# A change to a kernel

A Trainium2 kernel in raw Bass. Each change is traced through the code before it is run; then its result is given, and at the end why.

## The inputs

From the reference program:

~~~python
D_MODEL = 1024
BATCH = 1
SEQ = 256
DEPTH = 2
HEAD_DIM = 64
MOBA_HEADS = 8
SWA_HEADS = 8
SWA_KV_HEADS = 2
MOBA_WIDTH = MOBA_HEADS * HEAD_DIM
SWA_WIDTH = SWA_HEADS * HEAD_DIM
SWA_KV_WIDTH = SWA_KV_HEADS * HEAD_DIM
MIX_WIDTH = MOBA_WIDTH + SWA_WIDTH
IN_WIDTH = 3 * MOBA_WIDTH + SWA_WIDTH + 2 * SWA_KV_WIDTH
MOBA_BLOCK = 256
MOBA_TOPK = 3
MOBA_Q_CHUNK = 32
SWA_WINDOW = 128
D_FF = -(-8 * D_MODEL // (3 * 256)) * 256
ROPE_THETA = 10000.0
EPS = 1e-6
NEG_INF = -1e30
SPLIT_OFFSETS = [MOBA_WIDTH, 2 * MOBA_WIDTH, 3 * MOBA_WIDTH,
                 3 * MOBA_WIDTH + SWA_WIDTH, 3 * MOBA_WIDTH + SWA_WIDTH + SWA_KV_WIDTH]
kernel_name = "hymba_moba_swa_sink_sandwich_trunk"
_drawn_inputs = setup_inputs
def setup_inputs(seed: int = 0) -> dict:
    key = jax.random.key(seed)
    ks = jax.random.split(key, 16)
    f32 = jnp.float32
    def nrm(k, shape, scale):
        return jax.random.normal(k, shape, f32) * scale
    def gain(k, width):
        return 1.0 + 0.05 * jax.random.normal(k, (DEPTH, width), f32)
    return {
        "x": jax.random.normal(ks[0], (BATCH, SEQ, D_MODEL), f32),
        "w_in": nrm(ks[1], (DEPTH, D_MODEL, IN_WIDTH), D_MODEL ** -0.5),
        "b_in": nrm(ks[2], (DEPTH, IN_WIDTH), 0.02),
        "w_out": nrm(ks[3], (DEPTH, MIX_WIDTH, D_MODEL), MIX_WIDTH ** -0.5),
        "g_attn_pre": gain(ks[4], D_MODEL),
        "g_attn_post": gain(ks[5], D_MODEL),
        "g_moba_out": gain(ks[6], MOBA_WIDTH),
        "g_swa_out": gain(ks[7], SWA_WIDTH),
        "attn_sinks": nrm(ks[8], (DEPTH, SWA_HEADS), 0.5),
        "g_ffn_pre": gain(ks[9], D_MODEL),
        "g_ffn_post": gain(ks[10], D_MODEL),
        "w_gate": nrm(ks[11], (DEPTH, D_MODEL, D_FF), D_MODEL ** -0.5),
        "w_up": nrm(ks[12], (DEPTH, D_MODEL, D_FF), D_MODEL ** -0.5),
        "w_down": nrm(ks[13], (DEPTH, D_FF, D_MODEL), D_FF ** -0.5),
    }
def setup_inputs(seed=0):
    import zlib
    import numpy as np
    out = dict(_drawn_inputs(seed))
    spreads = {}
    factors = {'attn_sinks': 3.348}
    for name, (base, spread) in spreads.items():
        noise = np.random.default_rng([zlib.crc32(name.encode()), seed]).standard_normal(out[name].shape)
        drawn = base * np.exp(spread * noise) if base else spread * noise
        out[name] = __import__('jax').numpy.asarray(drawn.astype(out[name].dtype))
    for name, factor in factors.items():
        out[name] = (out[name] * factor).astype(out[name].dtype)
    return out
~~~

## The kernel

This version passes the check below. Parts that the changes do not touch are left out, as marked.

~~~python
from contextlib import ExitStack
import concourse.bass as bass
from concourse import mybir
F32 = mybir.dt.float32
F32R = mybir.dt.float32r
BF16 = mybir.dt.bfloat16
ACT = mybir.ActivationFunctionType
ALU = mybir.AluOpType
AX = mybir.AxisListType
P = 128
D = 1024
T = 2
SEQ = P * T
HEAD = 64
HEADS = 8
GROUP = HEADS * HEAD
KV = 2 * HEAD
IN = 4 * GROUP + 2 * KV
FF = 2816
BANK = 512
# ... lines 21 to 23 left out
MOBA, SWA = 0, 1
BLOCK = 2048
BLOCKS = [("in", 0, 8, 3 * GROUP + GROUP, 256)]
# ... lines 27 to 29 left out
BLOCKS += [("out", k, 4, col, BANK) for k in (4, 0) for col in (0, BANK)]
FIRST_FFN = len(BLOCKS)
FFN_CHUNKS = -(-FF // BANK)
for c in range(FF // BANK):
    BLOCKS += [(m, k, 4, c * BANK, BANK) for m in ("gate", "up") for k in (0, 4)]
LAST = FFN_CHUNKS - 1
LAST_COLS = FF - LAST * BANK
# ... lines 37 to 72 stand in the diff
def completes(b, t):
    m, k0, nk, col, n = BLOCKS[b]
    if m in ("down", "raw", "sum"):
        return [("down", t, c) for c in range(2)] if k0 + nk == KF else []
    if m == "out":
        return [("out", t, col // BANK)] if k0 == 0 else []
    if k0 + nk < D // P:
# ... lines 80 to 82 left out
class Order:
    def __init__(self, names):
        self.names = list(names)
        self.at = {n: i for i, n in enumerate(self.names)}
        self.n = len(self.names)
        self.said = 0
    def tick(self, name):
        assert self.names[self.said % self.n] == name, (self.names[self.said % self.n], name)
        self.said += 1
    def before(self, L, name):
        return L * self.n + self.at[name]
    def done(self, L, name):
        return L * self.n + self.at[name] + 1
HOLDS = [[] for _ in range(8)]
# ... lines 97 to 123 left out
BANK_OF = {name: b for b in range(8) for name in HOLDS[b]}
def trunk(nc, x_in, b_in, g_attn_pre, g_attn_post, g_moba, g_swa, sinks_in,
          g_ffn_pre, g_ffn_post, w_blocks, cos_in, sin_in, xT_first_in, xT_second_in, out):
    depth = b_in.shape[0]
    with ExitStack() as ctx:
        def sb(name, shape, dt=F32):
            return ctx.enter_context(nc.sbuf_tensor(name, shape, dt))
        def sem(name):
# ... lines 132 to 138 stand in the diff
        gain_a = gains[:, 0:D]
        gain_ffn = gains[:, D:2 * D]
        bias = gain_ffn.rearrange("p (a n) -> p a n", a=2)
        gain_b = sb("gain_b", [P, D])
        work = sb("work", [P, 11, BANK])
# ... lines 144 to 151 left out
        work_row = work[:].rearrange("p a n -> p (a n)")
# ... lines 153 to 160 left out
        with ExitStack() as mixers:
            def mixer_sb(name, shape):
                return mixers.enter_context(nc.sbuf_tensor(name, shape, F32))
# ... lines 164 to 173 stand in the diff
        ident = sb("ident", [P, P])
        masks = sb("masks", [P, 4, P], BF16)
        cos = sb("cos", [P, T, HEAD // 2])
        sin = sb("sin", [P, T, HEAD // 2])
        sinks = sb("sinks", [P, 2, 4])
        neg_max = sb("neg_max", [P, 2, T, 2, 4])
        row_sum = sb("row_sum", [P, 2, T, 2, 4])
# ... lines 181 to 205 left out
        raw_in = [sem(f"raw_in{r}") for r in range(RAW)]
# ... lines 207 to 209 left out
        hi_ready = sem("hi_ready")
        lo_ready = sem("lo_ready")
        block_used = sem("block_used")
        full = [sem(f"full{b}") for b in range(8)]
        drained = [sem(f"drained{b}") for b in range(8)]
        hiT_ready = sem("hiT_ready")
        x_ready = sem("x_ready")
        rows_ready = sem("rows_ready")
# ... lines 218 to 235 left out
        crossed_in = [sem(f"crossed_in{t}") for t in range(T)]
        f_hi_ready = sem("f_hi_ready")
        last_silu_ready = sem("last_silu_ready")
        f_lo_ready = sem("f_lo_ready")
# ... lines 240 to 246 stand in the diff
        joined = sem("joined")
        m1_kept = sem("m1_kept")
# ... lines 249 to 255 stand in the diff
        SQ_Y = Order([(ph, t, c) for ph, t in tiles for c in range(2)])
        groups = [(SWA, 0), (SWA, 1), (MOBA, 0), (MOBA, 1)]
        O_READY, R_O, O_SCALED = (Order(groups) for _ in range(3))
        later = [(1, 1), (2, 0), (2, 1), (3, 0), (3, 1)]
        turns = [(0, 0), (1, 0), (0, 1)] + later
        def turned(L, key):
            return len(turns) * L + turns.index(key) + 1
# ... lines 263 to 270 left out
        def transposed(name):
            if name[0] == "ht":
                return actT, 4 * name[3], 4, name[2]
            return actT, 4 * name[1], 4, name[2]
        def f_blocks(c):
            return min(4, KF - 4 * c)
        def f_count(L, c):
            return L * FFN_CHUNKS + c + 1
        def f_view(c, t):
            return crossed[t][:, 0:f_blocks(c) * P].rearrange("p (i k b) -> p k i b", i=4, b=32)
# ... lines 281 to 297 stand in the diff
            return f_odd(c, t, 1) if c < FAST_CHUNKS and t == 1 else f_view(c, t)
        def sums_of(n):
            return sums[n % SUMS]
        def sums_done(L, n):
            return L * FAST + n + 1
        def early_cols(b, p):
            n = BLOCKS[b][4]
            return slice(EARLY[b][p][0] * n, EARLY[b][p][1] * n)
        def tokens(t):
            return slice(t * P, (t + 1) * P)
        def broadcast(row, width):
            return row.rearrange("(a n) -> a n", a=1).broadcast_to([P, width])
        block = ctx.enter_context(nc.Block())
        @block.sync
        def _(sp):
            def place_free(sem, count):
# ... lines 314 to 325 stand in the diff
                sp.dma_start(bias[:, ci % 2, 0:n], broadcast(b_in[L, col:col + n], n)).then_inc(bias_in[ci % 2], 16)
            def load_sinks(L):
                sp.dma_start(sinks[:].rearrange("p j i -> p (j i)"), broadcast(sinks_in[L], HEADS)
                             ).then_inc(sinks_loaded, 16)
            def projected(L, ci, t):
                name = ("proj", ci, t)
                place_free(drained[BANK_OF[name]], HELD[BANK_OF[name]].done(L, name) + 1)
            def load_part(b, p):
                cols = early_cols(b, p)
                sp.dma_start(raw[:, b, cols], w_blocks[0, b, :, cols]).then_inc(part_in.get((b, p), raw_in[b]), 16)
# ... lines 336 to 350 left out
            for L in range(depth):
                for b in LOADED[RAW + 1:]:
                    load_block(L, b)
                    if b == 6:
                        place_free(rows_ready, ROWS.done(L, (0, 1)))
                        sp.dma_start(gain_a[:, 0:GROUP], broadcast(g_moba[L], GROUP)).then_inc(gain_a_in, 16)
                        sp.dma_start(gain_a[:, GROUP:D], broadcast(g_swa[L], GROUP)).then_inc(gain_a_in, 16)
                        sp.dma_start(gain_b[:], broadcast(g_attn_post[L], D)).then_inc(gain_b_in, 16)
# ... lines 359 to 367 left out
                    if b == 15:
                        projected(L, 4, 1)
                        sp.dma_start(gain_ffn, broadcast(g_ffn_pre[L], D)).then_inc(gain_ffn_in, 16)
                    if b == 24:
                        place_free(x_ready, X_READY.done(L, (0, 1)))
# ... lines 373 to 379 stand in the diff
                    load_sinks(following)
                    for b in range(RAW + 1):
                        load_block(following, b)
            sp.wait_ge(x_ready, X_READY.done(depth - 1, (1, 0)))
            sp.dma_start(out[0, tokens(0), :], x[:, 0, :]).then_inc(out_done, 16)
            for c in range(2):
                sp.wait_ge(half_ready, c + 1)
                cols = slice(c * BANK, (c + 1) * BANK)
                sp.dma_start(out[0, tokens(1), cols], x[:, 1, cols]).then_inc(out_done, 16)
            sp.wait_ge(out_done, 16 * 3)
        @block.gpsimd
        def _(pool):
            for b in range(8):
                pool.sem_inc(drained[b], 1)
            pool.sem_inc(block_used, USED.n)
            for t in range(T):
                for half in range(2):
# ... lines 397 to 399 left out
                    pool.sem_inc(drained[b], 1)
# ... lines 401 to 403 left out
                pool.sem_inc(rows_ready, 1)
# ... lines 405 to 416 left out
            PER_LAYER = 12
            n_step = [0]
            def link(L, ins):
                n_step[0] += 1
                ins.then_inc(pool_step, 1)
                pool.wait_ge(pool_step, n_step[0])
            def rms_x(L, ph, t):
                pool.wait_ge(squares_x, SQ_X.done(L, (ph, t)))
                nc.gpsimd.tensor_tensor(ss_x[:, t:t + 1], ss_x[:, t:t + 1], eps, ALU.add).then_inc(eps_added, 1)
# ... lines 426 to 429 left out
            def rms_y(L, ph, t):
                pool.wait_ge(squares_y, SQ_Y.done(L, (ph, t, 0)))
                add = nc.gpsimd.tensor_tensor(ss_y[:, t, 0:1], ss_y[:, t, 0:1], eps, ALU.add)
                if (L, ph, t) == (depth - 1, 1, 1):
                    add.then_inc(last_eps_ready, 1)
# ... lines 435 to 444 left out
            def rms_o(L, g, t):
                b = BANK_OF["pv", g, t]
                pool.wait_ge(drained[b], HELD[b].done(L, ("pv", g, t)) + 1)
# ... lines 448 to 451 left out
            def exchange(L, c, t):
                pool.wait_ge(squares_ready[t], f_count(L, c))
                if L or c:
                    pool.wait_ge(f_lo_ready, F_PARTS.before(L, (c, t)) - 1)
                if 0 < c <= FAST_CHUNKS:
                    pool.wait_ge(s_added, FAST_CHUNKS * L + c)
                n = 32 * f_blocks(c)
                for i in range(4):
                    for j in range(4):
# ... lines 461 to 487 stand in the diff
            for L in range(depth):
                rms_o(L, SWA, 0)
                rms_o(L, SWA, 1)
                rms_o(L, MOBA, 0)
                rms_o(L, MOBA, 1)
                rms_y(L, 0, 0)
# ... lines 494 to 507 stand in the diff
                if L < depth - 1:
                    rms_x(L + 1, 0, 0)
                rms_y(L, 1, 1)
                if L < depth - 1:
                    rms_x(L + 1, 0, 1)
                assert n_step[0] == (L + 1) * PER_LAYER - 2 * (L == depth - 1), n_step
        @block.scalar
        def _(act):
            def hi(L, b, wait=True):
                m, k0 = BLOCKS[b][0:2]
# ... lines 518 to 525 stand in the diff
                elif completes(last % NB, T - 1):
                    name = completes(last, T - 1)[-1]
                    act.wait_ge(full[BANK_OF[name]], HELD[BANK_OF[name]].done(L, name))
# ... lines 529 to 539 stand in the diff
                nc.scalar.activation(w["h"][:, b, cols], raw[:, b, cols], ACT.Copy
                                     ).then_inc(hi_part.get((b, p), hi_ready), 1)
            def hiT_early(t, k0, k1):
                if k0 == 0:
                    act.wait_ge(xT_in_done[t], 16)
                for k in range(k0, k1):
                    nc.scalar.activation(actT["h"][:, k, tokens(t)], xT[t][:, k, :], ACT.Copy, scale=gT[:, k:k + 1]
                                         ).then_inc(hiT_first[t], 1)
            def after(L, b):
                for c in freed_by(b):
                    hi(L, c)
            def hiT(L, name):
                b = BANK_OF[name]
                dst, k, nk, t = transposed(name)
                act.wait_ge(full[b], HELD[b].done(L, name))
# ... lines 555 to 558 left out
            def hi_f(L, c, t):
                act.wait_ge(crossed_in[t], f_count(L, c))
                nc.scalar.activation(f_part("h", c, t), f_from(c, t), ACT.Copy).then_inc(f_hi_ready, 1)
                F_PARTS.tick((c, t))
            def hi_s(L, c):
                act.wait_ge(s_added, FAST_CHUNKS * L + c + 1)
                nc.scalar.activation(s_tiles("h", c), s_raw.rearrange("p s k n -> p (s k) n"), ACT.Copy
                                     ).then_inc(s_hi_ready, 1)
            def keep_m1(L):
                act.wait_ge(block_used, USED.done(L, FIRST_LATE - 2) + USED.n)
                nc.scalar.activation(m1_sum, products[0][:], ACT.Copy).then_inc(m1_kept, 1)
# ... lines 570 to 574 left out
            def sum_y(L, ph, t, halves=(0, 1)):
                for c in halves:
                    name = ("down" if ph else "out", t, c)
                    b = BANK_OF[name]
                    act.wait_ge(full[b], HELD[b].done(L, name))
# ... lines 580 to 582 left out
            def keep_qk(L, ci, t):
                b = BANK_OF["qk", ci, t]
                act.wait_ge(full[b], HELD[b].done(L, ("qk", ci, t)))
                dst = (kT[SWA], qT[SWA], kT[MOBA], qT[MOBA])[ci]
                n = dst.shape[1]
                nc.scalar.activation(dst[:, :, tokens(t)], bank[b][:, 0:n * P].rearrange("p (i n) -> p i n", i=n),
                                     ACT.Copy).then_inc(drained[b], 1)
            def exps(L, g, r):
                t, pairs = ROUNDS[r]
                keys = P * (t + 1)
                for j in range(2):
                    b = BANK_OF["scores", g, r, j]
                    act.wait_ge(max_ready, MAX.done(L, (g, r, j)))
                    if (g, r) not in ((SWA, 0), (MOBA, 2)):
                        pg, pr = rounds[rounds.index((g, r)) - 1]
                        act.wait_ge(full[4 + j], HELD[4 + j].done(L, ("pt", pg, pr, j)))
# ... lines 599 to 603 left out
                    last.then_inc(drained[b], 1)
            def keep_probsT(L, g, r):
                for j in range(2):
                    b = BANK_OF["pt", g, r, j]
                    act.wait_ge(full[b], HELD[b].done(L, ("pt", g, r, j)))
                    if (g, r) not in ((SWA, 0), (MOBA, 2)):
# ... lines 610 to 612 left out
                        else:
                            act.wait_ge(full[7], HELD[7].done(L, ("pv", pg, ROUNDS[pr][0])))
                    nc.scalar.activation(probsT[g, r][:, j, :], bank[b][:], ACT.Copy).then_inc(drained[b], 1)
# ... lines 616 to 619 left out
            def sum_o(L, g, t):
                b = BANK_OF["pv", g, t]
                act.wait_ge(o_ready, O_READY.done(L, (g, t)))
                nc.scalar.activation(bank[b][:], o[t], ACT.Square, scale=GROUP ** -0.5, accum_out=ss_o[:, t:t + 1]
                                     ).then_inc(drained[b], 1)
            def silus(L, c, t):
# ... lines 626 to 628 left out
                act.wait_ge(full[b], HELD[b].done(L, name))
                if c == 0:
                    act.wait_ge(rstd_x_ready, R_X.done(L, (1, t)))
                else:
                    bu = BANK_OF["up", c - 1, t]
                    act.wait_ge(drained[bu], HELD[bu].done(L, ("up", c - 1, t)) + 1)
                nc.scalar.activation(silu[t][:, 0:n], bank[b][:, 0:n], ACT.Silu, scale=rstd_x[:, t:t + 1]
                                     ).then_inc(drained[b] if c < LAST else last_silu_ready, 1)
# ... lines 637 to 651 left out
            act.wait_ge(full[BANK_OF["proj", 0, 0]], HELD[BANK_OF["proj", 0, 0]].done(0, ("proj", 0, 0)))
            sum_x(0, 0, 1)
            for L in range(depth):
# ... lines 655 to 726 left out
                for c in range(1, FFN_CHUNKS):
# ... lines 728 to 732 left out
                    if c < FFN_CHUNKS - 1:
                        after(L, b + 2)
                        hi_f(L, c - 1, 0)
                        hi_f(L, c - 1, 1)
# ... lines 737 to 751 stand in the diff
                    act.wait_ge(x_ready, X_READY.done(L, (1, 0)))
                    sum_x(L + 1, 0, 0)
                    hiT(L + 1, ("ht", 0, 0, 0))
# ... lines 755 to 758 left out
                if L < depth - 1:
                    hi(L + 1, 3)
                    act.wait_ge(x_ready, X_READY.done(L, (1, 1)))
# ... lines 762 to 768 stand in the diff
                ins.then_inc(dve_step, 1)
                dve.wait_ge(dve_step, n_step[0])
            def lo(L, b):
# ... lines 772 to 784 stand in the diff
            def lo_early(b, p):
                cols = early_cols(b, p)
                if (b, p) in hi_part:
                    dve.wait_ge(hi_part[b, p], 1)
                else:
                    dve.wait_ge(hi_ready, b + 1)
                nc.vector.tensor_tensor(w["l"][:, b, cols], raw[:, b, cols], w["h"][:, b, cols].bitcast(F32),
                                        ALU.subtract).then_inc(lo_part.get((b, p), lo_ready), 1)
# ... lines 793 to 798 left out
            def loT(L, name):
                b = BANK_OF[name]
                dst, k, nk, t = transposed(name)
                dve.wait_ge(hiT_ready, HIT.done(L, name))
                nc.vector.tensor_tensor(dst["l"][:, k:k + nk, tokens(t)],
                                        bank[b][:, 0:nk * P].rearrange("p (k n) -> p k n", k=nk),
                                        dst["h"][:, k:k + nk, tokens(t)].bitcast(F32), ALU.subtract
                                        ).then_inc(drained[b], 1)
            def scale_rows(L, ph, t):
# ... lines 808 to 812 left out
                nc.vector.tensor_tensor(y[t].rearrange("p a n -> p (a n)"), x[:, t, :], gain, ALU.mult
                                        ).then_inc(rows_ready, 1)
                ROWS.tick((ph, t))
            def project(L, ci, t):
# ... lines 817 to 822 left out
                dve.wait_ge(full[b], HELD[b].done(L, ("proj", ci, t)))
                dst = v[MOBA][:, t, :] if ci == 4 else stage
# ... lines 825 to 830 left out
                nc.vector.scalar_tensor_tensor(dst[:, 0:n], bank[b][:, 0:n], rstd_x[:, t:t + 1],
                                               bias[:, ci % 2, 0:n], ALU.mult, ALU.add).then_inc(drained[b], 1)
                if ci < 4:
                    rotate(L, ci, t, n)
            def rotate(L, ci, t, n):
# ... lines 836 to 840 left out
                if (ci, t) in ((2, 1), (3, 0), (3, 1)):
                    past = {(2, 1): (1, 0), (3, 0): (1, 1), (3, 1): (2, 0)}[ci, t]
                    held = BANK_OF[("qk", *past)]
                    dve.wait_ge(full[held], HELD[held].done(L, ("qk", *past)))
                dve.wait_ge(drained[b], HELD[b].done(L, ("proj", ci, t)) + 1)
# ... lines 846 to 853 left out
                dst = roped[ci, t][:, 0:n].rearrange("p (i j d) -> p j i d", j=2, d=HEAD)
                nc.vector.tensor_tensor(dst[:, :, :, 0:half], straight[:, :, :, 0:half], crossed[:, :, :, half:HEAD],
                                        ALU.subtract)
                nc.vector.tensor_tensor(dst[:, :, :, half:HEAD], straight[:, :, :, half:HEAD], crossed[:, :, :, 0:half],
                                        ALU.add).then_inc(rotated, 1)
            def maxima(L, g, r):
# ... lines 860 to 870 left out
                for j in range(2):
                    b = BANK_OF["scores", g, r, j]
                    dve.wait_ge(full[b], HELD[b].done(L, ("scores", g, r, j)))
# ... lines 874 to 885 left out
            def normalise(L, g, t):
                b = BANK_OF["pv", g, t]
                sums = row_sum[:, g, t, :, :].rearrange("p j i -> p (j i)")
                dve.wait_ge(full[b], HELD[b].done(L, ("pv", g, t)))
# ... lines 890 to 905 left out
            def scale_y(L, ph, t):
                for c in range(2):
# ... lines 908 to 916 left out
                    nc.vector.tensor_tensor(y[t][:, c, :], bank[b][:], gain_b[:, c * BANK:(c + 1) * BANK], ALU.mult
                                            ).then_inc(drained[b], 1)
            def update_x(L, ph, t):
                b = BANK_OF["down" if ph else "out", t, 1]
                dve.wait_ge(drained[b], HELD[b].done(L, ("down" if ph else "out", t, 1)) + 1)
                dve.wait_ge(rstd_y_ready, R_Y.done(L, (ph, t)))
                nc.vector.scalar_tensor_tensor(x[:, t, :], y[t].rearrange("p a n -> p (a n)"), rstd_y[:, t:t + 1],
                                               x[:, t, :], ALU.mult, ALU.add).then_inc(x_ready, 1)
                X_READY.tick((ph, t))
            def finish_x():
                name = ("down", 1, 1)
                b = BANK_OF[name]
                dve.wait_ge(drained[b], HELD[b].done(depth - 1, name) + 1)
                dve.wait_ge(rstd_y_ready, R_Y.done(depth - 1, (1, 1)))
                for c in range(2):
                    cols = slice(c * BANK, (c + 1) * BANK)
                    nc.vector.scalar_tensor_tensor(x[:, 1, cols], y[1][:, c, :], rstd_y[:, 1:2], x[:, 1, cols],
                                                   ALU.mult, ALU.add).then_inc(half_ready, 1)
            def swiglu(L, c, t):
# ... lines 936 to 938 left out
                dve.wait_ge(full[b], HELD[b].done(L, name))
                if c < LAST:
                    bg = BANK_OF["gate", c, t]
                    dve.wait_ge(drained[bg], HELD[bg].done(L, ("gate", c, t)) + 1)
                else:
                    dve.wait_ge(last_silu_ready, T * L + t + 1)
                if c:
                    dve.wait_ge(squares_ready[t], f_count(L, c - 1))
                up = bank[b][:, 0:n] if c < LAST else bank[b][:, n:2 * n]
                nc.vector.scalar_tensor_tensor(f[t][:, 0:n], up, rstd_x[:, t:t + 1], silu[t][:, 0:n],
                                               ALU.mult, ALU.mult).then_inc(drained[b], 1)
            def squares_f(L, c, t):
# ... lines 951 to 953 left out
                dve.wait_ge(drained[b], HELD[b].done(L, name) + 1)
                if L or c:
                    dve.wait_ge(crossed_in[t], f_count(L, c) - 1)
# ... lines 957 to 959 left out
            def lo_f(L, c, t):
                dve.wait_ge(f_hi_ready, F_PARTS.done(L, (c, t)))
                nc.vector.tensor_tensor(f_part("l", c, t), f_from(c, t), f_part("h", c, t).bitcast(F32), ALU.subtract
                                        ).then_inc(f_lo_ready, 1)
            def add_s(L, c):
                for t in range(T):
                    dve.wait_ge(crossed_in[t], f_count(L, c))
                if L or c:
                    dve.wait_ge(s_lo_ready, FAST_CHUNKS * L + c)
# ... lines 969 to 971 left out
                nc.vector.tensor_tensor(s3, a11, a21, ALU.subtract)
                link(L, nc.vector.tensor_tensor(s1, a21, a22, ALU.add))
                link(L, nc.vector.tensor_tensor(s2, s1, a11, ALU.subtract))
                nc.vector.tensor_tensor(s4, a12, s2, ALU.subtract).then_inc(s_added, 1)
            def lo_s(L, c):
# ... lines 977 to 982 stand in the diff
            def join_first(L):
                _, m6, m5, _ = products
                dve.wait_ge(m1_kept, L + 1)
                join(L, 0, 0, m1_sum)
                dve.wait_ge(products_full, 3 * L + 1)
                link(L, nc.vector.tensor_tensor(u2, m1_sum, m6[:], ALU.add))
                dve.wait_ge(products_full, 3 * L + 2)
                link(L, nc.vector.tensor_tensor(u4, u2, m5[:], ALU.subtract))
                join(L, 0, 1, u4)
# ... lines 992 to 1013 left out
            for L in range(depth):
# ... lines 1015 to 1094 left out
                swiglu(L, 0, 1)
                after(L, 16)
                squares_f(L, 0, 1)
# ... lines 1098 to 1103 stand in the diff
                    if c < FFN_CHUNKS - 1:
                        if c <= FAST_CHUNKS:
                            add_s(L, c - 1)
                        lo_f(L, c - 1, 0)
                        lo_f(L, c - 1, 1)
                    swiglu(L, c, 0)
                    swiglu(L, c, 1)
                    if c < FFN_CHUNKS - 1:
                        squares_f(L, c, 0)
                    after(L, end)
                    if c < FFN_CHUNKS - 1:
# ... lines 1115 to 1133 stand in the diff
                    dve.wait_ge(x_ready, X_READY.done(L, (1, 0)))
                    scale_rows(L + 1, 0, 0)
                    lo(L + 1, 0)
# ... lines 1137 to 1149 left out
        def _(pe):
            def claim(L, name):
                b = BANK_OF[name]
                HELD[b].tick(name)
                pe.wait_ge(drained[b], HELD[b].before(L, name) + 1)
                return bank[b]
            def landed(L, name):
                b = BANK_OF[name]
                pe.wait_ge(drained[b], HELD[b].done(L, name) + 1)
            def multiply(L, t, b, halves=(0, 1), asks=None, apart=False):
                m, k0, nk, col, n = BLOCKS[b]
                first = b == FIRST_DOWN if m == "down" else k0 == (4 if m == "out" else 0)
                final = completes(b, t)
                if m == "in":
                    names = [("proj", (b + 1) // 2, t)]
                elif m == "down":
                    names = [("down", t, c) for c in range(2)]
                elif m == "out":
                    names = [("out", t, col // BANK)]
                else:
                    names = [(m, col // BANK, t)]
                if halves[0] == 0:
                    if t == 0 if asks is None else asks:
                        pe.wait_ge(lo_ready, L * NB + b + 1)
                    if first:
                        for name in names:
                            claim(L, name)
                if m == "down":
                    left = {s: f_tiles(s, k0 // 4, t)[:, k0 % 4:k0 % 4 + nk, :] for s in "hl"}
# ... lines 1179 to 1185 stand in the diff
                    steps.sort(key=lambda step: names.index(step[3]))
                for at, (k, s, r, name) in enumerate(steps):
                    c = name[2] if m == "down" else 0
                    if apart and at % (len(steps) // 2) == 0:
                        pe.wait_ge(joined, 4 * L + 1 + c)
                    ins = nc.tensor.matmul(bank[BANK_OF[name]][:, 0:n], left[s][:, k, :],
                                           right[r][:, k, c * BANK:c * BANK + n],
                                           start=first and k == 0 and (s, r) == ("h", "h"),
                                           stop=(name in final and k == nk - 1 or halves == (0,) and b == FIRST_LATE
                                                 ) and (s, r) == ("l", "h"), skip_group_check=b >= FIRST_LATE and (b, halves, c) != (FIRST_LATE, (0,), 1))
                    if name in final and k == nk - 1 and (s, r) == ("l", "h"):
                        ins.then_inc(full[BANK_OF[name]], 1)
                if t == T - 1 and halves[-1] == 1 and not final:
                    ins.then_inc(block_used, 1)
                    USED.tick(b)
                return ins
            def product(out_, left, right, first, last):
                for s, r in (("h", "h"), ("h", "l"), ("l", "h")):
                    ins = nc.tensor.matmul(out_[:], left[s], right[r], start=first and (s, r) == ("h", "h"),
                                           stop=last and (s, r) == ("l", "h"))
# ... lines 1206 to 1220 stand in the diff
                product(m1, a11, b11, first, last)
                product(x12, s4, b22, False, last)
                product(x11, a12, b21, False, last).then_inc(block_used, 1)
                USED.tick(b)
                pe.wait_ge(lo_ready, L * NB + b + 2)
                ends = [product(m6, s2, t2, first, last), product(m5, s1, t1, first, last),
                        product(m7, s3, t3, first, last)]
# ... lines 1228 to 1230 left out
                product(x21, a22, t4, False, last).then_inc(block_used, 1)
                USED.tick(b + 1)
            def early(b, t, p, *products, last=False):
                name = ("proj", b, t)
                nk, n = BLOCKS[b][2], BLOCKS[b][4]
                right = {s: w[s][:, b, :].rearrange("p (k n) -> p k n", k=nk) for s in "hl"}
                for s, r in products:
                    if (b, p) in hi_part:
                        pe.wait_ge((lo_part if r == "l" else hi_part)[b, p], 1)
                    else:
                        pe.wait_ge(lo_ready if r == "l" else hi_ready, b + 1)
                    for k in range(*EARLY[b][p]):
                        first = k == 0 and (s, r) == ("h", "h")
# ... lines 1244 to 1254 left out
            def transpose(L, name, src, n):
# ... lines 1256 to 1258 left out
                ins.then_inc(full[BANK_OF[name]], 1)
            def rows(L, ph, t):
                pe.wait_ge(rows_ready, ROWS.done(L, (ph, t)))
# ... lines 1262 to 1286 left out
            def values(L, g, r, j):
# ... lines 1288 to 1296 left out
                for n, i in enumerate(pairs):
                    h = 4 * j + i
                    cols = slice(h * HEAD, (h + 1) * HEAD) if g == MOBA else slice(j * HEAD, (j + 1) * HEAD)
                    for kb in range(blocks):
                        at = (n * blocks + kb) * P
# ... lines 1302 to 1320 left out
            hh, hl, lh = ("h", "h"), ("h", "l"), ("l", "h")
            warm(15)
            for t in range(T):
# ... lines 1324 to 1326 left out
                early(0, t, 3, hh, lh, hl, last=True).then_inc(full[BANK_OF["proj", 0, t]], 1)
# ... lines 1328 to 1334 left out
            early(1, 1, 1, hl).then_inc(block_used, 1)
            USED.tick(1)
            pe.wait_ge(const_ready, 8)
            for L in range(depth):
# ... lines 1339 to 1451 left out
                for c in range(1, FFN_CHUNKS):
                    b = FIRST_FFN + 4 * c
                    for q in range(2 if c == FFN_CHUNKS - 1 else 4):
# ... lines 1455 to 1463 stand in the diff
                f_landed(L, FFN_CHUNKS - 2, 0)
                multiply(L, 0, FIRST_LATE + 1)
                multiply(L, 0, FIRST_LATE + 2)
                f_landed(L, FFN_CHUNKS - 1, 0)
                multiply(L, 0, FIRST_LATE + 3)
# ... lines 1469 to 1477 left out
def kernel(**inputs):
# ... lines 1479 to 1490 left out
    for b, at in enumerate(LOADED):
        m, k, nk, col, n = BLOCKS[at]
# ... lines 1493 to 1500 left out
    gains = arrays["g_attn_pre"][0].reshape(D // P, P).T
# ... lines 1502 to 1509 left out
~~~

## The check

Each version is built for the chip and then run in the instruction-level simulator with its race detector on. The run must end, and the outputs must be finite and agree with the reference within bounds. A version can fail by a data race, a semaphore race, a deadlock, NaN or inf, wrong values, a read of memory that it has not written, or a refusal by the build. The simulator fills memory that was never written with NaN and refuses most reads of bytes that still belong to an earlier tile.

## Change 1, to the kernel above

~~~diff
--- before.py
+++ after.py
@@ -37,36 +37,34 @@
 BLOCKS += [("both", k, 4, LAST * BANK, BANK) for k in (0, 4)]
 FIRST_DOWN = len(BLOCKS)
 KF = FF // P
-FAST = 6
+FAST = 4
 FAST_CHUNKS = FAST // 2
-BLOCKS += [("down", 2 * FAST, 2, 0, D)]
-for k in range(0, 2 * FAST, 2):
-    BLOCKS += [("raw", k, 2, 0, D), ("sum", k, 2, 0, D)]
-BLOCKS += [("down", k, 2, 0, D) for k in range(2 * FAST + 2, KF, 2)]
+RAW_AT = []
+for n in range(FAST):
+    if n < FAST - 1:
+        BLOCKS += [("down", 2 * (FAST + n), 2, 0, D)]
+    RAW_AT += [len(BLOCKS)]
+    BLOCKS += [("raw", 2 * n, 2, 0, D), ("sum", 2 * n, 2, 0, D)]
+FIRST_LATE = len(BLOCKS)
+BLOCKS += [("down", k, 2, 0, D) for k in range(4 * FAST - 2, KF, 2)]
 NB = len(BLOCKS)
-FIRST_RAW = FIRST_DOWN + 1
-FIRST_LATE = FIRST_RAW + 2 * FAST
 LOADED = [b for b in range(NB) if BLOCKS[b][0] != "sum"]
 NL = len(LOADED)
 PROJ_COLS = [(4 * GROUP, 256), (3 * GROUP, BANK), (GROUP, BANK), (0, BANK), (2 * GROUP, BANK)]
 EARLY = {0: ((0, 2), (2, 4), (4, 6), (6, 8)), 1: ((0, 2), (2, 4))}
 RAW = 3
 SLOTS = 4
-SUMS = 3
-SKIP_AT = 26
-assert NB % SLOTS == 0
-def slot(b):
-    return b % SLOTS
+SUMS = 2
+def slot(L, b):
+    return (L * NB + b) % SLOTS
 def before(b):
     return b - SLOTS
-def raw_slot(b):
-    n = LOADED.index(b)
-    return n % RAW if n < SKIP_AT else (n - NL) % RAW
-def raw_before(b):
-    n = LOADED.index(b) - 1
-    while raw_slot(LOADED[n]) != raw_slot(b):
-        n -= 1
-    return LOADED[n]
+def load_count(L, b):
+    return L * NL + LOADED.index(b)
+def raw_slot(L, b):
+    return load_count(L, b) % RAW
+def raw_done(L, b):
+    return (load_count(L, b) // RAW + 1) * 16
 def freed_by(b):
     needs = [max(before(x) for x in range(c + 1)) for c in range(NB)]
     return [c for c in range(NB) if needs[c] == b]
@@ -132,7 +130,7 @@
             return ctx.enter_context(nc.semaphore(name))
         x = sb("x", [P, T, D])
         actT = {s: sb("actT_" + s, [P, D // P, SEQ], F32R) for s in "hl"}
-        fT = {s: sb("fT_" + s, [P, 40, P], F32R) for s in "hl"}
+        fT = {s: sb("fT_" + s, [P, 36, P], F32R) for s in "hl"}
         raw = sb("raw", [P, RAW, BLOCK])
         w = {s: sb("w_" + s, [P, SLOTS, BLOCK], F32R) for s in "hl"}
         gains = sb("gains", [P, 2 * D])
@@ -164,10 +162,8 @@
             v = {MOBA: mixer_sb("v_moba", [P, T, GROUP]), SWA: mixer_sb("v_swa", [P, T, KV])}
             qT = {g: mixer_sb(f"qT_{g}", [P, 4, SEQ]) for g in (MOBA, SWA)}
             kT = {MOBA: mixer_sb("kT_0", [P, 4, SEQ]), SWA: mixer_sb("kT_1", [P, 1, SEQ])}
-        sums_own = sb("sums_own", [P, 2, 2 * BANK])
-        fX = {s: sb("fX_" + s, [P, 10, P], F32R) for s in "hl"}
-        sums = [sums_own[:], gains[:].rearrange("p (a n) -> p a n", a=2),
-                work_row[:, 0:4 * BANK].rearrange("p (a n) -> p a n", a=2)]
+        fX = {s: sb("fX_" + s, [P, 16, P], F32R) for s in "hl"}
+        sums = [gains[:].rearrange("p (a n) -> p a n", a=2), work_row[:, 0:4 * BANK].rearrange("p (a n) -> p a n", a=2)]
         m1_sum = rope_tmp
         u4, u2, u3, u7 = (work[:, q, :] for q in (0, 2, 3, 2))
         s_raw = work_row[:, 0:2 * BANK].rearrange("p (s k n) -> p s k n", s=4, k=2)
@@ -240,7 +236,6 @@
         s_added = sem("s_added")
         s_hi_ready = sem("s_hi_ready")
         s_lo_ready = sem("s_lo_ready")
-        sums_step = sem("sums_step")
         sums_ready = sem("sums_ready")
         products_full = sem("products_full")
         second_begun = sem("second_begun")
@@ -249,7 +244,6 @@
         pool_step = sem("pool_step")
         dve_step = sem("dve_step")
         HELD = [Order(names) for names in HOLDS]
-        RAW_IN = [Order([b for b in LOADED if raw_slot(b) == n]) for n in range(RAW)]
         USED = Order([b for b in range(NB) if not completes(b, T - 1)])
         tiles = [(ph, t) for ph in range(2) for t in range(T)]
         X_READY, ROWS, SQ_X, R_X, R_Y = (Order(tiles) for _ in range(5))
@@ -281,17 +275,16 @@
         def f_odd(c, t, u):
             return crossed[t].rearrange("p (i k u b) -> p u k i b", i=4, u=2, b=32)[:, u]
         def f_tiles(s, c, t):
-            if c < FAST_CHUNKS and t == 0:
-                return fT[s][:, 4 * c:4 * c + 4, :]
-            if c < FAST_CHUNKS - 1:
-                return fT[s][:, 4 * FAST_CHUNKS + 2 * c:, :][:, 0:2, :]
-            if c == FAST_CHUNKS - 1:
-                return fX[s][:, 8:10, :]
+            if c < FAST_CHUNKS:
+                return fT[s][:, 14 * c + 4 * t:14 * c + 4 + 2 * t, :]
             if c == FAST_CHUNKS:
-                return fT[s][:, 32:40, :].rearrange("p (k t) n -> p t k n", t=2)[:, t]
-            return actT[s][:, 4 * (c - 4):4 * (c - 4) + f_blocks(c), tokens(t)]
+                return fT[s][:, 28 + 4 * t:32 + 4 * t, :]
+            if c < LAST:
+                at = 8 * (c - FAST_CHUNKS - 1) + 4 * t
+                return fX[s][:, at:at + 4, :]
+            return actT[s][:, 0:f_blocks(c), tokens(t)]
         def s_tiles(s, c):
-            return fX[s][:, 0:8, :] if c == FAST_CHUNKS - 1 else fT[s][:, 16 + 8 * c:24 + 8 * c, :]
+            return fT[s][:, 14 * c + 6:14 * c + 14, :]
         def f_part(s, c, t):
             return f_tiles(s, c, t).rearrange("p k (i b) -> p k i b", b=32)
         def f_from(c, t):
@@ -314,12 +307,12 @@
                 sp.wait_ge(sem, count)
                 sp.sem_inc(places_free, 1)
             def load_block(L, b, wait=True):
-                r = raw_slot(b)
+                r = raw_slot(L, b)
                 if wait:
-                    past_L, past = (L, raw_before(b)) if raw_before(b) < b else (L - 1, raw_before(b))
-                    place_free(lo_ready, past_L * NB + past + 1)
-                    if BLOCKS[past][0] == "raw":
-                        place_free(sums_ready, sums_done(past_L, BLOCKS[past][1] // 2))
+                    past_L, past = divmod(load_count(L, b) - RAW, NL)
+                    place_free(lo_ready, past_L * NB + LOADED[past] + 1)
+                    if BLOCKS[LOADED[past]][0] == "raw":
+                        place_free(sums_ready, sums_done(past_L, BLOCKS[LOADED[past]][1] // 2))
                 sp.dma_start(raw[:, r, :], w_blocks[L, LOADED.index(b)]).then_inc(raw_in[r], 16)
             def load_bias(L, ci):
                 col, n = PROJ_COLS[ci]
@@ -373,7 +366,7 @@
                         sp.dma_start(gain_b[:], broadcast(g_ffn_post[L], D)).then_inc(gain_b_in, 16)
                 if L < depth - 1:
                     following = L + 1
-                    place_free(rows_ready, ROWS.done(L, (1, 1)))
+                    place_free(lo_ready, L * NB + RAW_AT[2] + 2)
                     sp.dma_start(gain_a, broadcast(g_attn_pre[following], D)).then_inc(gain_a_in, 16)
                     load_bias(following, 0)
                     load_bias(following, 1)
@@ -461,27 +454,6 @@
                         ins = nc.gpsimd.tensor_copy(crossed[t][32 * j:32 * j + 32, i * n:(i + 1) * n],
                                                     squares[t][32 * i:32 * i + 32, j * n:(j + 1) * n])
                 ins.then_inc(crossed_in[t], 1)
-            def add_squares(L, n):
-                b = FIRST_RAW + 2 * n
-                r = raw_slot(b)
-                dst = sums_of(n)
-                b12, b11, b22, b21 = (raw[:, r, q * BANK:(q + 1) * BANK] for q in range(4))
-                pool.wait_ge(raw_in[r], RAW_IN[r].done(L, b) * 16)
-                if n >= SUMS:
-                    pool.wait_ge(lo_ready, L * NB + b + 2 - 2 * SUMS)
-                if n == 2:
-                    pool.wait_ge(s_lo_ready, FAST_CHUNKS * (L + 1))
-                    pool.wait_ge(drained[BANK_OF["both", LAST, 1]],
-                                 HELD[BANK_OF["both", LAST, 1]].done(L, ("both", LAST, 1)) + 1)
-                nc.gpsimd.tensor_tensor(dst[:, 0, :].rearrange("p (a n) -> p a n", a=2),
-                                        raw[:, r, BANK:3 * BANK].rearrange("p (a n) -> p a n", a=2),
-                                        b12.unsqueeze(1).broadcast_to([P, 2, BANK]), ALU.subtract
-                                        ).then_inc(sums_step, 1)
-                pool.wait_ge(sums_step, 2 * (L * FAST + n) + 1)
-                nc.gpsimd.tensor_tensor(dst[:, 1, 0:BANK], dst[:, 0, BANK:2 * BANK], b11, ALU.add).then_inc(sums_step, 1)
-                pool.wait_ge(sums_step, 2 * (L * FAST + n) + 2)
-                nc.gpsimd.tensor_tensor(dst[:, 1, BANK:2 * BANK], b21, dst[:, 1, 0:BANK], ALU.subtract
-                                        ).then_inc(sums_ready, 1)
             pool.wait_ge(const_ready, 8)
             rms_x(0, 0, 0)
             rms_x(0, 0, 1)
@@ -494,14 +466,7 @@
                 rms_x(L, 1, 0)
                 rms_y(L, 0, 1)
                 rms_x(L, 1, 1)
-                for c in range(FFN_CHUNKS - 2):
-                    for t in range(T):
-                        exchange(L, c, t)
-                pool.wait_ge(crossed_in[T - 1], f_count(L, FFN_CHUNKS - 3))
-                for n in range(FAST):
-                    add_squares(L, n)
-                    pool.wait_ge(sums_ready, sums_done(L, n))
-                for c in (FFN_CHUNKS - 2, FFN_CHUNKS - 1):
+                for c in range(FFN_CHUNKS):
                     for t in range(T):
                         exchange(L, c, t)
                 rms_y(L, 1, 0)
@@ -518,8 +483,8 @@
                 if m == "sum":
                     act.wait_ge(sums_ready, sums_done(L, k0 // 2))
                 else:
-                    r = raw_slot(b)
-                    act.wait_ge(raw_in[r], RAW_IN[r].done(L, b) * 16)
+                    r = raw_slot(L, b)
+                    act.wait_ge(raw_in[r], raw_done(L, b))
                 last = before(b)
                 if last < 0 and completes(last % NB, T - 1):
                     pass
@@ -529,11 +494,11 @@
                 elif wait:
                     act.wait_ge(block_used, USED.done(L, last % NB) + (USED.n if last >= 0 else 0))
                 if m == "sum":
-                    nc.scalar.activation(w["h"][:, slot(b), :].rearrange("p (a n) -> p a n", a=2), sums_of(k0 // 2),
+                    nc.scalar.activation(w["h"][:, slot(L, b), :].rearrange("p (a n) -> p a n", a=2), sums_of(k0 // 2),
                                          ACT.Copy).then_inc(hi_ready, 1)
                 else:
                     at = BANK if m == "raw" else 0
-                    nc.scalar.activation(w["h"][:, slot(b), at:], raw[:, r, at:], ACT.Copy).then_inc(hi_ready, 1)
+                    nc.scalar.activation(w["h"][:, slot(L, b), at:], raw[:, r, at:], ACT.Copy).then_inc(hi_ready, 1)
             def hi_early(b, p):
                 cols = early_cols(b, p)
                 act.wait_ge(part_in.get((b, p), raw_in[b]), 16)
@@ -737,15 +702,16 @@
                         if c <= FAST_CHUNKS:
                             hi_s(L, c - 1)
                         after(L, b + 3)
-                for b in range(FIRST_DOWN, NB - 4):
-                    if b == FIRST_LATE - 2:
+                hi_f(L, FFN_CHUNKS - 2, 0)
+                after(L, FIRST_DOWN)
+                hi_f(L, FFN_CHUNKS - 2, 1)
+                for b in range(FIRST_DOWN + 1, NB - 4):
+                    if b == RAW_AT[FAST - 1]:
                         keep_m1(L)
                     after(L, b)
-                    if b == NB - 8:
-                        hi_f(L, FFN_CHUNKS - 2, 0)
-                hi_f(L, FFN_CHUNKS - 2, 1)
-                hi_f(L, FFN_CHUNKS - 1, 0)
-                hi_f(L, FFN_CHUNKS - 1, 1)
+                    if b == RAW_AT[1]:
+                        hi_f(L, FFN_CHUNKS - 1, 0)
+                        hi_f(L, FFN_CHUNKS - 1, 1)
                 sum_y(L, 1, 0)
                 if L < depth - 1:
                     hi(L + 1, 0)
@@ -762,7 +728,7 @@
                     sum_x(L + 1, 0, 1)
         @block.vector
         def _(dve):
-            PER_LAYER = 14 + 2 * FAST_CHUNKS + 4
+            PER_LAYER = 14 + 2 * FAST_CHUNKS + 2 * FAST + 4
             n_step = [0]
             def link(L, ins):
                 n_step[0] += 1
@@ -772,13 +738,13 @@
                 dve.wait_ge(hi_ready, L * NB + b + 1)
                 m, k0 = BLOCKS[b][0:2]
                 if m == "sum":
-                    low, high = (w[s][:, slot(b), :].rearrange("p (a n) -> p a n", a=2) for s in "lh")
+                    low, high = (w[s][:, slot(L, b), :].rearrange("p (a n) -> p a n", a=2) for s in "lh")
                     nc.vector.tensor_tensor(low, sums_of(k0 // 2), high.bitcast(F32), ALU.subtract
                                             ).then_inc(lo_ready, 1)
                 else:
                     at = BANK if m == "raw" else 0
-                    nc.vector.tensor_tensor(w["l"][:, slot(b), at:], raw[:, raw_slot(b), at:],
-                                            w["h"][:, slot(b), at:].bitcast(F32), ALU.subtract).then_inc(lo_ready, 1)
+                    nc.vector.tensor_tensor(w["l"][:, slot(L, b), at:], raw[:, raw_slot(L, b), at:],
+                                            w["h"][:, slot(L, b), at:].bitcast(F32), ALU.subtract).then_inc(lo_ready, 1)
             def after(L, b):
                 for c in freed_by(b):
                     lo(L, c)
@@ -977,6 +943,18 @@
                 dve.wait_ge(s_hi_ready, FAST_CHUNKS * L + c + 1)
                 nc.vector.tensor_tensor(s_tiles("l", c), s_raw.rearrange("p s k n -> p (s k) n"),
                                         s_tiles("h", c).bitcast(F32), ALU.subtract).then_inc(s_lo_ready, 1)
+            def add_squares(L, n):
+                b = RAW_AT[n]
+                r = raw_slot(L, b)
+                dst = sums_of(n)
+                b12, b11, b22, b21 = (raw[:, r, q * BANK:(q + 1) * BANK] for q in range(4))
+                dve.wait_ge(raw_in[r], raw_done(L, b))
+                link(L, nc.vector.tensor_tensor(dst[:, 0, :].rearrange("p (a n) -> p a n", a=2),
+                                                raw[:, r, BANK:3 * BANK].rearrange("p (a n) -> p a n", a=2),
+                                                b12.unsqueeze(1).broadcast_to([P, 2, BANK]), ALU.subtract))
+                link(L, nc.vector.tensor_tensor(dst[:, 1, 0:BANK], dst[:, 0, BANK:2 * BANK], b11, ALU.add))
+                nc.vector.tensor_tensor(dst[:, 1, BANK:2 * BANK], b21, dst[:, 1, 0:BANK], ALU.subtract
+                                        ).then_inc(sums_ready, 1)
             def join(L, t, c, what):
                 x = bank[BANK_OF["down", t, c]]
                 nc.vector.tensor_tensor(x[:], x[:], what, ALU.add).then_inc(joined, 1)
@@ -1098,6 +1076,8 @@
                 for c in range(1, FFN_CHUNKS):
                     b = FIRST_FFN + 4 * c
                     end = b + (1 if c == FFN_CHUNKS - 1 else 3)
+                    if c == FFN_CHUNKS - 1:
+                        add_squares(L, 0)
                     after(L, b)
                     for q in range(b + 1, end):
                         after(L, q)
@@ -1115,19 +1095,29 @@
                         squares_f(L, c, 1)
                     if c <= FAST_CHUNKS:
                         lo_s(L, c - 1)
-                for b in range(FIRST_DOWN, NB - 7):
-                    after(L, b)
+                first, second, third, fourth = RAW_AT
+                add_squares(L, 1)
                 lo_f(L, FFN_CHUNKS - 2, 0)
                 squares_f(L, FFN_CHUNKS - 1, 0)
-                join_first(L)
-                after(L, NB - 7)
-                after(L, NB - 6)
+                after(L, FIRST_DOWN)
                 lo_f(L, FFN_CHUNKS - 2, 1)
                 squares_f(L, FFN_CHUNKS - 1, 1)
-                after(L, NB - 5)
+                after(L, first)
+                add_squares(L, 2)
+                after(L, first + 1)
+                after(L, first + 2)
+                after(L, second)
+                add_squares(L, 3)
                 lo_f(L, FFN_CHUNKS - 1, 0)
+                lo_f(L, FFN_CHUNKS - 1, 1)
+                after(L, second + 1)
+                after(L, second + 2)
+                after(L, third)
+                after(L, third + 1)
+                join_first(L)
+                after(L, fourth)
+                after(L, fourth + 1)
                 join_second(L)
-                lo_f(L, FFN_CHUNKS - 1, 1)
                 scale_y(L, 1, 0)
                 update_x(L, 1, 0)
                 if L < depth - 1:
@@ -1179,7 +1169,7 @@
                 else:
                     left = {s: actT[s][:, k0:k0 + nk, tokens(t)] for s in "hl"}
                 n = min(n, BANK)
-                right = {s: w[s][:, slot(b), :].rearrange("p (k n) -> p k n", k=nk) for s in "hl"}
+                right = {s: w[s][:, slot(L, b), :].rearrange("p (k n) -> p k n", k=nk) for s in "hl"}
                 steps = [(k, s, r, name) for k in range(halves[0] * nk // 2, (halves[-1] + 1) * nk // 2)
                          for s, r in (("h", "h"), ("h", "l"), ("l", "h")) for name in names]
                 if final or apart:
@@ -1206,15 +1196,15 @@
                 return ins
             def squares(L, n):
                 c, k = n // 2, n % 2
-                b = FIRST_RAW + 2 * n
+                b = RAW_AT[n]
                 first, last = n == 0, n == FAST - 1
                 m1, m6, m5, m7 = products
                 x11, x12, x21 = (bank[BANK_OF["down", t, q]] for t, q in ((0, 0), (0, 1), (1, 0)))
                 a11, a12 = ({s: f_tiles(s, c, 0)[:, 2 * k + u, :] for s in "hl"} for u in range(2))
                 a22 = {s: f_tiles(s, c, 1)[:, k, :] for s in "hl"}
                 s1, s3, s2, s4 = ({s: s_tiles(s, c)[:, 2 * q + k, :] for s in "hl"} for q in range(4))
-                b11, b22, b21 = ({s: w[s][:, slot(b), q * BANK:(q + 1) * BANK] for s in "hl"} for q in range(1, 4))
-                t1, t3, t2, t4 = ({s: w[s][:, slot(b + 1), q * BANK:(q + 1) * BANK] for s in "hl"} for q in range(4))
+                b11, b22, b21 = ({s: w[s][:, slot(L, b), q * BANK:(q + 1) * BANK] for s in "hl"} for q in range(1, 4))
+                t1, t3, t2, t4 = ({s: w[s][:, slot(L, b + 1), q * BANK:(q + 1) * BANK] for s in "hl"} for q in range(4))
                 pe.wait_ge(f_lo_ready, F_PARTS.done(L, (c, 1)))
                 pe.wait_ge(s_lo_ready, FAST_CHUNKS * L + c + 1)
                 pe.wait_ge(lo_ready, L * NB + b + 1)
@@ -1455,9 +1445,10 @@
                         multiply(L, 0, b + q)
                         multiply(L, 1, b + q)
                 f_landed(L, FFN_CHUNKS - 3, T - 1)
-                multiply(L, 0, FIRST_DOWN)
-                multiply(L, 1, FIRST_DOWN)
                 for n in range(FAST):
+                    if n < FAST - 1:
+                        multiply(L, 0, RAW_AT[n] - 1)
+                        multiply(L, 1, RAW_AT[n] - 1)
                     squares(L, n)
                 multiply(L, 1, FIRST_LATE, (0,), asks=True).then_inc(second_begun, 1)
                 multiply(L, 0, FIRST_LATE, asks=False, apart=True)
~~~

### Trace

1. The diff, hunk by hunk.
 - Block table: `FAST` 6→4, one "down" block before each of the first three raw pairs, `SUMS` 3→2, `slot` and `raw_slot` now take `L`.
 - `fT` 40→36 tiles.
 - `sums_own` is removed and `fX` goes 10→16 tiles. `sums` is now `gains` and `work_row`.
 - `sums_step` and `RAW_IN` are removed.
 - `f_tiles` and `s_tiles` are laid out anew.
 - `load_block` waits are rewritten. The gain reload now waits on `lo_ready`.
 - `add_squares` moves from Pool to DVE, and Pool exchanges run straight through.
 - ACT, DVE and PE tails are reordered. `PER_LAYER` grows by `2 * FAST`.

2. Block numbers. There are 9 "in" and 4 "out" blocks, so `FIRST_FFN` = 13. Adding 20 gate/up and 2 "both" blocks gives `FIRST_DOWN` = 35. Then come 35 down k8, 36/37 raw/sum, 38 down k10, 39/40, 41 down k12, 42/43 and 44/45. `FIRST_LATE` = 46, and 46..49 carry k 14, 16, 18, 20. K tiles 0..21 are covered once. `NB` = 50 and `NL` = 46. Layer 1 block 0 has slot 50%4 = 2, and its `before` is layer 0 block 46, also slot 2. The rotating slot agrees with `before(b)`.

3. Do raw slots count correctly? Block 39 has load index 38, slot 2, and `raw_done` = (12+1)*16 = 208. Layer 1 block 0 has count 46, slot 1, past count 43 (block 47). Counts per slot rise by one per load. A reload waits for `lo_ready`, and for `sums_ready` when the predecessor is raw, so each raw buffer has one load in flight.

4. Can the new DVE order hang?
 - `add_squares(L, 0)` needs raw 36, already read by `lo(36)` in `after(L, 32)`.
 - `add_squares(L, 1)` needs load index 38, which waits for `lo(35)`.
 - `add_squares(L, 2)` needs index 40, behind `lo(38)`.
 - `add_squares(L, 3)` needs index 41, behind `lo(39)` and sum 1.

 All of these come earlier in DVE order. ACT does `hi_f(4,0)`, hi 39, `hi_f(4,1)`, hi 40..43, `hi_f(5,*)`, hi 44..47, then `keep_m1`. hi 39 needs block 35 used. hi 43 needs block 39 used, which PE posts after `lo(39)`. `keep_m1` waits for block 44, whose `lo` precedes `join_first`. No cycle appears in the printed lines.

5. Exchange for chunk 4, t=0 waits for `F_PARTS.before(L, (4, 0)) - 1`, so `lo_f(3,0)` is done. Chunk 5 needs `squares_f(5,0)` and `lo_f(4,0)`, both before the DVE's `lo_f(5,0)`. Pool no longer waits on sums, and this chain advances.

6. Are sums overwritten early? Sum 0 (gains) is last read by `lo(37)`, and `add_squares(L, 2)` follows it on DVE; `lo` had waited for `hi`. Sum 1 (work) ends at `lo(40)`, before `add_squares(L, 3)`. Writing `u4` in `join_first` follows `lo(45)`. The gain reload waits for L*50+44, which is `lo(43)`, the last gains reader. The DVE links number 2 per call times 4, matching `2 * FAST`. Those links also cover read-after-write between the dependent Vector additions, which the Trainium skill's Vector engine page says the drain alone does not make safe.

7. f tiles. c=0 holds 0..3, 4..5, and s 6..13. c=1 holds 14..27. c=2 holds 28..35 of 36. c=3 and c=4 fill `fX` 0..15. c=5 uses `actT` tiles 0..1, written by `hi_f(5,*)` after hi 39 waited for block 35, so PE has finished block 33. The indices fit.

8. Where does `fX` lie? It is allocated after `with ExitStack() as mixers` has closed, so it reuses that memory. The mixer bytes per partition are:
 - `v_moba` 2·512·4 = 4096
 - `v_swa` 1024
 - two `qT` of 4·256·4 = 4096 each
 - `kT_0` 4096
 - `kT_1` 1024

 The total is 18432. The old tensors were `sums_own` 2·1024·4 = 8192 plus `fX` 2·10·512 = 10240, exactly 18432. The new `fX` is 2·16·512 = 16384. The hole is 2048 bytes short of filled.

9. What takes the remaining 2048 bytes? The next allocations are `ident` 512, `masks` 4·128·2 = 1024, `cos` 2·32·4 = 256 and `sin` 256. These sum to 2048. With freed space reused in order, `ident` starts at offset 16384 from the mixer base. `kT_0` spans 13312..17408 and `kT_1` spans 17408..18432, in dictionary order. So `ident` and the first half of `masks` lie on the last head pair of `kT_0`. The rest of `masks`, with `cos` and `sin`, lies on `kT_1`. The constants are live throughout both layers, unlike `fX`, which is live only in the FFN.

10. Is anything ordering those accesses? `keep_qk(L, 0, 1)` has ACT write `kT[SWA][:, :, tokens(1)]`, offsets 17920..18432, all of `cos` and `sin`. It waits only for `full[b]` of its transpose. DVE's `rotate` for later `ci` reads `cos` and `sin`. Its printed waits concern its own projection bank and, for (2,1), (3,0) and (3,1), a past `full`; none waits directly for an ACT `keep_qk`. (Some of `rotate` is left out.) Likewise, `keep_qk(L, 2, 0)` writes over `ident` while PE's later transposes read it, and PE's `claim` concerns PSUM banks only. Even where accesses are ordered, `masks` and the rotary tables would be garbage, and layer 1 would use them again.

11. Could the overlap be absent? Only if the allocator declined to reuse the remainder of the freed region. The old exact equality of 18432 argues that the region is reused and had to be filled. The left-out lines do not stand between `fX` and `ident`: the hunk's lines 164–173 adjoin `ident`.

12. Product banks: `lo(36)` still follows `swiglu(4,1)` on DVE, and the "down" banks are claimed at block 35, as the PE lines show. `m1` starts at n=0 and stops at n=3. Nothing new arises here.

13. Weighing. The schedule, counts and tile indices hold. The `fX` tensors, 2048 bytes short of the hole, let long-lived constants fall on `kT`, written by ACT without order against DVE readers. The detector should meet that first as a race in layer 0. Behind it the simulator would refuse reads of masks and tables whose bytes now belong to `kT`. The remaining doubt is the allocator's placement. The forecast is a data race.

Verdict before the run: it fails with a data race (chance of passing: 22 in 100).

### Result

The version failed with a data race.

~~~text
RaceCondition: Single-core race (core 0)
READ(sin) without proper synchronization with prior op WRITE(kT_1) which is Activation instruction #41, but this READ is only synchronized with Activation instructions through #29.
Prior Instruction I-1069 : ACT Activation wait:S[full6]>=4 out=[dt.float32@kT_1_set+128:[[256, 128], [1, 128]]] in=[dt.float32@bank6_set:[[512, 128], [1, 128]], 0, 1, 0] func=ActivationFunctionType.Copy  update:S[drained6]++1
Current Instruction I-1877 : DVE TensorTensor wait:S[drained1]>=2 out=[dt.float32@work_set+5120:[[5632, 128], [1, 512]]] in=[dt.float32@work_set:[[5632, 128], [1, 512]], dt.float32@sin_set+32:[[64, 128], [0, 8], [0, 2], [1, 32]]] op=AluOpType.mult 
~~~

## Trying a fix

Steps 8 to 10 found it: the two `fX` tensors take 16384 of the 18432 mixer bytes, so `sin` falls within `kT_1`. In the message ACT's I-1069 writes `kT_1`, and DVE's I-1877 reads `sin`, synchronised through Activation #29 where #41 is needed. The 2048 bytes must be filled.

~~~diff
--- before.py
+++ after.py
@@ -163,5 +163,5 @@
             qT = {g: mixer_sb(f"qT_{g}", [P, 4, SEQ]) for g in (MOBA, SWA)}
             kT = {MOBA: mixer_sb("kT_0", [P, 4, SEQ]), SWA: mixer_sb("kT_1", [P, 1, SEQ])}
-        fX = {s: sb("fX_" + s, [P, 16, P], F32R) for s in "hl"}
+        fX = {s: sb("fX_" + s, [P, 18, P], F32R) for s in "hl"}
         sums = [gains[:].rearrange("p (a n) -> p a n", a=2), work_row[:, 0:4 * BANK].rearrange("p (a n) -> p a n", a=2)]
         m1_sum = rope_tmp
~~~

Two tensors of 18 tiles occupy 2·18·512 = 18432 bytes, so `ident`, `masks`, `cos` and `sin` start past the mixers. `f_tiles` still uses tiles 0 to 15. `fT` gave up 4096 bytes, so the total stays below the old one. The remaining risk is a later fault that the early race hid: the Vector engine's earlier writes of `gains` and `work`, or a wait in a left-out line. The printed order of both looks sound. Chance of passing: 80 in 100.

The patched version passed the check.

The run confirms that the padding ends the overlap and that no second fault was hidden; the patched version was not run on a chip. The patch cures the fault, adds no wait, and keeps the whole change, giving up 2048 bytes per partition of the space saved. "The 2048 bytes must be filled" is a little too strong: allocating before the mixer scope every later tensor that the gap would otherwise take and that is live beside the mixers would also do, untested here. Moving only `ident`, `masks`, `cos` and `sin` would not, because `sinks`, `neg_max` and `row_sum` are allocated next and would slide into the gap on `kT_0`.

## Why change 1 failed

A live constant may not share bytes with a tensor written during its life; the rule comes from the code's sizes and the message. Before the change `sums_own` 8192 plus `fX` 10240 covered the mixer space exactly, and only that protected the constants. A chip would be harmed too (not run): the copy replaces rotary values that are read afterwards, and the Trainium skill says engines synchronise only through semaphores.

The trace in hindsight. Steps 8 to 10 decided it. Step 10 has one false phrase: "PE's `claim` concerns PSUM banks only". `claim` waits on `drained[b]`, which `keep_qk` also raises, so it can order PE after that copy. The `ident` and `masks` clobber that step names is likely but not in the message; the patched version does not have it, since both now lie past the mixers. Step 1 is loose on `PER_LAYER`: it gains the term `2 * FAST` = 8, but `2 * FAST_CHUNKS` falls from 6 to 4, so it grows from 24 to 30. The failing run bears out step 11's reading that the freed region is reused in order. Step 10 leaned on a partly left-out `rotate`; the patched version's pass agrees with the counts of steps 2 to 7 and 12.

To carry over. When a tensor that reuses a closed scope's memory is shrunk or removed, add up the bytes of the freed region and of its new tenants: whatever is allocated next slides into the gap. Its life must not overlap that of the old tensors on the same bytes, in either direction, and the last use of one must be ordered before the first write of the other.
